# A change to a kernel

A Trainium2 kernel in Tile for eight cores. Each change is traced through the code before it is run; then its result is given, and at the end why.

## The inputs

From the reference program:

~~~python
D_MODEL = 2048
BATCH = 1
SEQ = 512
DEPTH = 1
HEAD_DIM = 128
N_HEADS_A = D_MODEL // 256
N_KV_A = max(1, N_HEADS_A // 4)
N_HEADS_B = D_MODEL // 256
GRID_W = 64
NA_ROWS = 8
NA_COLS = 16
Q_BLOCK = 128
ROPE_THETA = 10000.0
ROPE_AXIS_DIM = HEAD_DIM // 2
D_FF = -(-(8 * D_MODEL) // (3 * 256)) * 256
NORM_EPS = 1e-6
IN_SPLITS = (
    N_HEADS_A * HEAD_DIM,
    N_KV_A * HEAD_DIM,
    N_KV_A * HEAD_DIM,
    N_HEADS_B * HEAD_DIM,
    N_HEADS_B * HEAD_DIM,
    N_HEADS_B * HEAD_DIM,
    D_MODEL,
    D_MODEL,
)
D_IN = sum(IN_SPLITS)
kernel_name = "hybrid_gqa_natten_gated_encoder_block"
_drawn_inputs = setup_float32
def setup_float32(seed: int = 0) -> dict:
    key = jax.random.key(0)
    ks = jax.random.split(key, 20)
    f32 = jnp.float32
    D = D_MODEL
    def w(k, shape, fan_in):
        return jax.random.normal(k, shape, f32) * (fan_in ** -0.5)
    def gain(k, shape):
        return 1.0 + 0.05 * jax.random.normal(k, shape, f32)
    return {
        "x": jax.random.normal(ks[0], (BATCH, SEQ, D), f32),
        "c": jax.random.normal(ks[1], (BATCH, D), f32),
        "w_ada": w(ks[2], (DEPTH, D, 6 * D), D) * 0.5,
        "b_ada": 0.02 * jax.random.normal(ks[3], (DEPTH, 6 * D), f32),
        "norm1_w": gain(ks[4], (DEPTH, D)),
        "w_in": w(ks[5], (DEPTH, D, D_IN), D),
        "q_norm_w": gain(ks[6], (DEPTH, HEAD_DIM)),
        "k_norm_w": gain(ks[7], (DEPTH, HEAD_DIM)),
        "nat_rpb": 0.1 * jax.random.normal(ks[8], (DEPTH, N_HEADS_B, 2 * NA_ROWS - 1, 2 * NA_COLS - 1), f32),
        "w_oa": w(ks[9], (DEPTH, N_HEADS_A * HEAD_DIM, D), N_HEADS_A * HEAD_DIM),
        "w_ob": w(ks[10], (DEPTH, N_HEADS_B * HEAD_DIM, D), N_HEADS_B * HEAD_DIM),
        "w_out": w(ks[11], (DEPTH, D, D), D),
        "norm2_w": gain(ks[12], (DEPTH, D)),
        "w_ffn_gate": w(ks[13], (DEPTH, D, D_FF), D),
        "w_ffn_up": w(ks[14], (DEPTH, D, D_FF), D),
        "w_ffn_down": w(ks[15], (DEPTH, D_FF, D), D_FF),
        "final_w": gain(ks[16], (D,)),
    }
def setup_float32(seed=0):
    import zlib
    import numpy as np
    out = dict(_drawn_inputs(seed))
    spreads = {}
    factors = {'b_ada': 3.074,
     'norm1_w': 8.0,
     'q_norm_w': 8.0,
     'k_norm_w': 8.0,
     'nat_rpb': 8.0,
     'norm2_w': 3.782}
    for name, (base, spread) in spreads.items():
        noise = np.random.default_rng([zlib.crc32(name.encode()), seed]).standard_normal(out[name].shape)
        drawn = base * np.exp(spread * noise) if base else spread * noise
        out[name] = __import__('jax').numpy.asarray(drawn.astype(out[name].dtype))
    for name, factor in factors.items():
        out[name] = (out[name] * factor).astype(out[name].dtype)
    return out
def setup_inputs():
    return {k: jnp.asarray(v).astype(jnp.bfloat16) for k, v in setup_float32(0).items()}
~~~

## The kernel

This version passes the check below. Parts that the changes do not touch are left out, as marked.

~~~python
import numpy as np
import ml_dtypes
import concourse.bass as bass
from concourse import mybir
ALL8 = ("core_a", "core_b", "hbm")
BF = mybir.dt.bfloat16
HF = mybir.dt.float16
F32 = mybir.dt.float32
AF = mybir.ActivationFunctionType
OP = mybir.AluOpType
AX = mybir.AxisListType
EPS = 1e-6
NEG = -1e30
def input_shard_spec():
    return {
        "x": (None, None, ALL8),
        "c": (None, ALL8),
        "w_ada": (None, ALL8, None),
        "norm2_w": (None, ALL8),
        "final_w": (ALL8,),
        "nat_rpb": (None, ALL8, None, None),
        "w_oa": (None, None, ALL8),
# ... lines 23 to 56 left out
def kernel(tc, ins, outs):
    nc = tc.nc
    G = [list(range(8))]
# ... lines 60 to 70 left out
    with (
# ... lines 72 to 74 left out
        tc.tile_pool(name="dr", bufs=1, space=bass.MemoryType.DRAM) as dp,
        tc.manual_schedule(engines={mybir.EngineType.PE, mybir.EngineType.SP, mybir.EngineType.DVE, mybir.EngineType.Activation, mybir.EngineType.Pool}),
    ):
        def mm_ps(name):
            return pp.tile([128, 512], F32, name=name, tag="mm", bufs=4)
        def tr_ps(name, dt=BF):
            return pp.tile([128, 1024], dt, name=name, tag="tr", bufs=2)
        def sm_ps(name):
            return pp.tile([128, 512], F32, name=name, tag="sm", bufs=2)
        def group(*dsts, stream=None):
            cm = tc.collective(replica_groups=G, shared_outs=list(dsts), sems=len(dsts), stream=stream)
            return [cm, cm.__enter__(), 0]
        def send(g, dst, src):
            recv = g[1].sems[g[2]]
            g[2] += 1
            inc = g[1].remote_dma_broadcast_einops(dst, src, remote_sem=recv, repeat="R p f -> S p R f")
            g[1].wait_inc(recv, inc, acquire=[dst])
        def done(g):
            g[0].__exit__(None, None, None)
        def after(dma, src):
            tc.add_manual_dep(dma.ins, src.ins.name, mybir.DependencyInfo(mybir.DependencyClass.Sync, mybir.DependencyReason.DATA), reason="queue order")
        def rsqrt_mean(out_ap, in_ap, inv_n):
            first = nc.vector.tensor_scalar(out=in_ap, in0=in_ap, scalar1=inv_n, scalar2=EPS, op0=OP.mult, op1=OP.add)
            nc.gpsimd.tensor_tensor(out=out_ap, in0=in_ap, in1=mhalf[:, 0:in_ap.shape[1]], op=OP.pow)
            return first
        w_gu = big.tile([128, 16, 1408], BF, name="w_gu", offset=0)
        adaG = big.tile([128, 2, 2048], BF, name="adaG", offset=45056)
        adaS = big.tile([128, 2, 2, 2048], BF, name="adaS", offset=61440)
        w_oab = big.tile([128, 2, 8, 256], BF, name="w_oab", offset=77824)
        w_o = big.tile([128, 16, 256], BF, name="w_o", offset=86016)
        wG = big.tile([128, 2, 16, 256], BF, name="wG", offset=94208)
        ada1 = big.tile([128, 2, 4096], BF, name="ada1", offset=110592)
        wA = big.tile([128, 16, 384], BF, name="wA", offset=126976)
        hT = big.tile([128, 2, 8, 512], HF, name="hT", offset=139264)
        xn = big.tile([128, 4, 256], HF, name="xn", offset=155648)
        hs = [big.tile([128, 2, 256], HF, name=f"hs{h}", offset=157696 + 1024 * h) for h in range(2)]
        hq = big.tile([128, 16, 128], HF, name="hq", offset=166912)
        kvall = big.tile([128, 8, 256], HF, name="kvall", offset=171008)
        c_sb = pool.tile([128, 2], BF, name="c_sb")
        brow = pool.tile([114, 128], BF, name="brow")
        cst = pool.tile([128, 1152], BF, name="cst")
        idf = pool.tile([128, 128], F32, name="idf")
        ident16 = pool.tile([128, 128], HF, name="ident16")
        cs = pool.tile([128, 2, 4, 64], F32, name="cs")
        wqk = pool.tile([128, 256], BF, name="wqk")
        fw = pool.tile([128, 256], BF, name="fw")
        xs = pool.tile([128, 4, 256], BF, name="xs")
        mhalf = pool.tile([128, 16], F32, name="mhalf")
        nc.vector.memset(mhalf[:], -0.5)
        dummy = pool.tile([128, 1], F32, name="dummy")
        nc.scalar.activation(out=dummy[:], in_=mhalf[:, 0:1], func=AF.Silu)
        rt = pool.tile([128, 15], BF, name="rt")
# ... lines 127 to 131 left out
        w_ada = ins["w_ada"][0].rearrange("(p a) n -> p a n", p=128)
        def ld_ada(dst, lo, n=2048):
            return nc.sync.dma_start(out=dst, in_=w_ada[:, :, lo:lo + n])
        for b in range(4):
# ... lines 136 to 147 left out
        ssq = pool.tile([128, 4], F32, name="ssq")
        sq_last = []
        for b in range(4):
            junk = pool.tile([128, 256], BF, name=f"junk{b}", tag="junk", bufs=2)
            sq_last.append(nc.vector.scalar_tensor_tensor(out=junk[:], in0=xs[:, b, :], scalar=1.0, in1=xs[:, b, :], op0=OP.mult, op1=OP.mult, accum_out=ssq[:, b:b + 1]))
        cact = pool.tile([128, 2], HF, name="cact")
# ... lines 154 to 160 left out
        ssqa = pool.tile([128, 8, 4], F32, name="ssqa")
        pall = pool.tile([128, 8, 32], F32, name="pall")
        gA = group(ssqa[:], pall[:], hT[:, 0], hT[:, 1], kvall[:])
        send(gA, ssqa[:], ssq[:])
        nc.scalar.activation(out=dummy[:], in_=mhalf[:, 0:1], func=AF.Sigmoid)
        def modpart(ps, w, j0, lo, n):
            for j in range(n):
                for a in range(2):
                    nc.tensor.matmul(ps[:, j0 + j:j0 + j + 1], lhsT=w[:, a, lo + 128 * j:lo + 128 * j + 128], rhs=cact[:, a:a + 1], start=(a == 0), stop=(a == 1))
        def modown(dst, allp, o, j):
            nc.vector.tensor_reduce(out=dst, in_=allp[:, :, bass.ds(pv_ * 2 + o, 2)].rearrange("p r m -> p m r"), axis=AX.X, op=OP.add)
            nc.vector.tensor_tensor(out=dst, in0=dst, in1=bcol[:, bass.ds(pv_ * 2 + 16 * j, 2)], op=OP.add)
        ms = pool.tile([128, 4], F32, name="ms")
        nc.vector.tensor_reduce(out=ms[:], in_=ssqa[:].rearrange("p r b -> p b r"), axis=AX.X, op=OP.add)
        rs1 = pool.tile([128, 4], F32, name="rs1")
        ms_last = rsqrt_mean(rs1[:], ms[:], 1.0 / 2048)
        ps_n = sm_ps("ps_n")
        bcol = pool.tile([128, 114], F32, name="bcol")
# ... lines 179 to 185 left out
        for h in range(2):
            for m in range(2):
                ptx[h, m] = tr_ps(f"pt_x{h}{m}", HF) if h == 0 else pp.tile([128, 1024], HF, name=f"pt_x{h}{m}", tag="mm", bufs=4)
        def xt(h):
            for m in range(2):
                for b in range(2):
                    nc.tensor.transpose(ptx[h, m][:, 128 * b:128 * b + 128], xn[:, 2 * h + b, 128 * m:128 * m + 128], ident16[:])
            nc.vector.tensor_copy(out=hs[h][:, 0, :], in_=ptx[h, 0][:, 0:256])
            return nc.scalar.copy(out=hs[h][:, 1, :], in_=ptx[h, 1][:, 0:256])
        ps_w = pp.tile([128, 512], F32, name="ps_w", tag="mm", bufs=4)
        def warm_up(n):
            for i in range(n):
                nc.tensor.matmul(ps_w[:, 0:256], lhsT=ident16[:], rhs=xn[:, i % 4, :], start=True, stop=True)
# ... lines 199 to 201 left out
        part = pool.tile([128, 32], F32, name="part")
# ... lines 203 to 210 left out
        ash = pool.tile([128, 32], F32, name="ash")
        nc.vector.tensor_reduce(out=ash[:], in_=pall[:].rearrange("p r j -> p j r"), axis=AX.X, op=OP.add)
        nc.vector.tensor_tensor(out=ash[:], in0=ash[:], in1=bcol[:, 0:32], op=OP.add)
        A1 = pool.tile([128, 16], F32, name="A1")
# ... lines 215 to 223 left out
        def ld(dst, col, w, a0=0, a1=16):
            return nc.sync.dma_start(out=dst, in_=w_in[:, a0:a1, bass.ds(col, w)])
# ... lines 226 to 233 left out
        fl = pool.tile([128, 2], F32, name="fl")
# ... lines 235 to 239 left out
        wB = big.tile([128, 16, 384], BF, name="wB", offset=110592)
        ld(wB[:, :, 0:128], pid * 128 + 1536, 128)
        Mt = dp.tile([8, 128, 8], BF, name="Mt")
        for r in range(8):
            nc.sync.dma_start(out=Mt[r], in_=rt[:, 7 - r:15 - r])
        bt = pool.tile([128, 384], BF, name="bt", tag="bt")
        m_ap = Mt[:]
        warm_up(7)
        def h_rhs(h, k):
            return hT[:, h, k // 2, 256 * (k % 2):256 * (k % 2) + 256]
        def h_tok(b, k):
            o = 256 * (k % 2) + 128 * (b % 2)
            return hT[:, b // 2, k // 2, o:o + 128]
        sg = pool.tile([128, 2, 2, 512], BF, name="sg")
        def gate(g, h, kk=((0, 16),)):
            ps = [mm_ps(f"ps_g{g}{h}{m}") for m in range(2)]
            for k0, k1 in kk:
                for m in range(2):
                    for k in range(k0, k1):
                        nc.tensor.matmul(ps[m][:, 0:256], lhsT=wG[:, g, k, 128 * m:128 * m + 128], rhs=h_rhs(h, k), start=(k == 0), stop=(k == 15))
            for m in range(2):
                nc.scalar.activation(out=sg[:, g, m, 256 * h:256 * h + 256], in_=ps[m][:, 0:256], func=AF.Sigmoid)
# ... lines 262 to 271 left out
        csq = pool.tile([128, 2, 64], F32, name="csq")
        nc.vector.tensor_scalar(out=csq[:, 0], in0=cs[:, 0, bass.ds(qv, 1), :].rearrange("p o d -> p (o d)"), scalar1=fl[:, 0:1], scalar2=fl[:, 1:2], op0=OP.mult, op1=OP.add)
        nc.vector.tensor_scalar(out=csq[:, 1], in0=cs[:, 1, bass.ds(qv, 1), :].rearrange("p o d -> p (o d)"), scalar1=fl[:, 0:1], scalar2=None, op0=OP.mult)
        wq = pool.tile([128, 256], F32, name="wq")
        nc.vector.tensor_scalar(out=wq[:, 128:256], in0=wqk[:, 128:256], scalar1=fl[:, 0:1], scalar2=fl[:, 1:2], op0=OP.mult, op1=OP.add)
        nc.vector.tensor_scalar(out=wq[:, 0:128], in0=wqk[:, 0:128], scalar1=128.0 ** -0.5, scalar2=None, op0=OP.mult)
        ps = mm_ps("ps_kv")
        for k in range(16):
            nc.tensor.matmul(ps[:, 0:256], lhsT=hq[:, k, :], rhs=wA[:, k, 128:384], start=(k == 0), stop=(k == 15))
        kvs = pool.tile([128, 2, 64, 2], HF, name="kvs")
        sqk = pool.tile([128, 2], F32, name="sqk")
        for j in range(2):
            jk = pool.tile([128, 256], BF, name=f"jkk{j}", tag="junk", bufs=2)
            nc.scalar.activation(out=jk[:, 0:128], in_=ps[:, 128 * j:128 * j + 128], func=AF.Square, accum_out=sqk[:, j:j + 1])
        rqk = pool.tile([128, 2], F32, name="rqk")
        rsqrt_mean(rqk[:], sqk[:], 1.0 / 128)
        nc.vector.tensor_scalar(out=rqk[:], in0=rqk[:], scalar1=fl[:, 0:1], scalar2=fl[:, 1:2], op0=OP.mult, op1=OP.add)
        kn = big.tile([128, 2, 64, 2], F32, name="kn", offset=160768)
        k0 = big.tile([128, 2, 64, 2], F32, name="k0", offset=161792)
        k1 = big.tile([128, 2, 64, 2], F32, name="k1", offset=162816)
        for j in range(2):
            nc.vector.scalar_tensor_tensor(out=kn[:, j].rearrange("p a t -> p (a t)"), in0=ps[:, 128 * j:128 * j + 128], scalar=rqk[:, j:j + 1],
                                           in1=wq[:, 128:256], op0=OP.mult, op1=OP.mult)
        nc.vector.tensor_tensor(out=k0[:], in0=kn[:], in1=csq[:, 0].unsqueeze(1).unsqueeze(3).to_broadcast([128, 2, 64, 2]), op=OP.mult)
        for e in range(2):
            nc.vector.tensor_tensor(out=k1[:, :, :, e], in0=kn[:, :, :, 1 - e], in1=csq[:, 1].unsqueeze(1).to_broadcast([128, 2, 64]), op=OP.mult)
        for e in range(2):
            kv_last = nc.vector.tensor_tensor(out=kvs[:, :, :, e], in0=k0[:, :, :, e], in1=k1[:, :, :, e], op=(OP.subtract if e == 0 else OP.add))
        gate(1, 1)
        send(gA, kvall[:], kvs[:].rearrange("p j a t -> p (j a t)"))
        done(gA)
        def nr1(ps_ap, name):
            sq = pool.tile([128, 1], F32, name=f"sq{name}", tag="sq", bufs=3)
            jk = pool.tile([128, 256], BF, name=f"jk{name}", tag="junk", bufs=2)
            nc.scalar.activation(out=jk[:, 0:128], in_=ps_ap, func=AF.Square, accum_out=sq[:])
            rq = pool.tile([128, 1], F32, name=f"rq{name}", tag="rq", bufs=3)
            rsqrt_mean(rq[:], sq[:], 1.0 / 128)
            return ps_ap, rq, name
        def nr2(st, w_ap, c_ap, s_ap):
            ps_ap, rq, name = st
            qn = big.tile([128, 64, 2], F32, name=f"qn{name}", tag="qn", bufs=2, offset=163840)
            nc.vector.scalar_tensor_tensor(out=qn[:].rearrange("p a t -> p (a t)"), in0=ps_ap, scalar=rq[:], in1=w_ap, op0=OP.mult, op1=OP.mult)
            t0 = big.tile([128, 64, 2], F32, name=f"t0{name}", tag="t0", bufs=2, offset=164864)
            t1 = big.tile([128, 64, 2], F32, name=f"t1{name}", tag="t1", bufs=2, offset=165888)
            qr = pool.tile([128, 64, 2], HF, name=f"qr{name}", tag="qr", bufs=5)
            nc.vector.tensor_tensor(out=t0[:], in0=qn[:], in1=c_ap.unsqueeze(2).to_broadcast([128, 64, 2]), op=OP.mult)
            for e in range(2):
                nc.vector.tensor_tensor(out=t1[:, :, e], in0=qn[:, :, 1 - e], in1=s_ap, op=OP.mult)
            for e in range(2):
                nc.vector.tensor_tensor(out=qr[:, :, e], in0=t0[:, :, e], in1=t1[:, :, e], op=(OP.subtract if e == 0 else OP.add))
            return qr[:].rearrange("p a t -> p (a t)")
        qT = pool.tile([128, 512], HF, name="qT")
        qr = []
        st = []
        def q2(b):
            qr.append(nr2(st[b], wq[:, 0:128], cs[:, 0, b, :], cs[:, 1, b, :]))
        for b in range(4):
            ps = mm_ps(f"ps_q{b}")
            for k in range(16):
                nc.tensor.matmul(ps[:, 0:128], lhsT=h_tok(b, k), rhs=wA[:, k, 0:128], start=(k == 0), stop=(k == 15))
            st.append(nr1(ps[:, 0:128], f"q{b}"))
            if b:
                q2(b - 1)
        q2(3)
        wg_d = ins["w_ffn_gate"][0].rearrange("(k p) n -> p k n", p=128)
        wu_d = ins["w_ffn_up"][0].rearrange("(k p) n -> p k n", p=128)
        def ld_g(lo, hi, k0=0, k1=16):
            return nc.sync.dma_start(out=w_gu[:, k0:k1, lo:hi], in_=wg_d[:, k0:k1, lo:hi])
        def ld_u(lo, hi, o=768):
            return nc.sync.dma_start(out=w_gu[:, :, o + lo:o + hi], in_=wu_d[:, :, lo:hi])
        after(ld(wB[:, :, 256:384], pid * 128 + 1536 + 2048, 128), kv_last)
        nc.sync.dma_start(out=w_oab[:, 0], in_=ins["w_oa"][0].rearrange("(h p) n -> p h n", p=128))
        c0 = nc.sync.dma_start(out=w_oab[:, 1], in_=ins["w_ob"][0].rearrange("(h p) n -> p h n", p=128))
        c1 = ld_ada(adaS[:, 1], 8192)
        c2 = ld_ada(adaS[:, 0], 6144)
        after(c2, c0)
        c3 = ld_ada(adaG[:], 4096)
        after(c3, c1)
        nc.scalar.activation(out=dummy[:], in_=mhalf[:, 0:1], func=AF.Exp)
        qkB = pool.tile([128, 2, 512], HF, name="qkB")
        vB = pool.tile([128, 4, 128], BF, name="vB")
        def projB(j, h):
            ps = mm_ps(f"ps_b{j}{h}")
            for k in range(16):
                nc.tensor.matmul(ps[:, 0:256], lhsT=wB[:, k, 128 * j:128 * j + 128], rhs=h_rhs(h, k), start=(k == 0), stop=(k == 15))
            nc.scalar.mul(out=qkB[:, j, 256 * h:256 * h + 256], in_=ps[:, 0:256], mul=(128.0 ** -0.5 if j == 0 else 1.0))
        P = {}
        def rowmax(ps, w, name):
            nm = pool.tile([128, 1], F32, name=f"nm{name}", tag="nm", bufs=4)
            nc.vector.tensor_reduce(out=nm[:], in_=ps[:, 0:w], axis=AX.X, op=OP.max, negate=True)
            P[name] = (ps, nm, w)
        def E(name):
            ps, nm, w = P[name]
            pe = big.tile([128, 512], BF, name=f"pe{name}", tag="pe", bufs=4, offset=156672)
            sm = pool.tile([128, 1], F32, name=f"sm{name}", tag="smx", bufs=4)
            nc.scalar.activation(out=pe[:, 0:w], in_=ps[:, 0:w], func=AF.Exp, bias=nm[:], accum_out=sm[:])
            P[name] = (pe, sm, w)
        def N(name):
            pe, sm, w = P[name]
            ri = pool.tile([128, 1], F32, name=f"ri{name}", tag="ri", bufs=4)
            nc.vector.reciprocal(ri[:], sm[:])
            nc.vector.tensor_scalar(out=pe[:, 0:w], in0=pe[:, 0:w], scalar1=ri[:], scalar2=None, op0=OP.mult)
        KB = [(0, 256, 0), (0, 384, 256), (128, 384, 256), (256, 256, 640)]
        KT = {"A": [[0, 1, 2, 3]] * 4, "B": [[0, 1], [0, 1, 2], [1, 2, 3], [2, 3]]}
        kT = pool.tile([128, 4, 128], HF, name="kT")
        vA = pool.tile([128, 4, 128], HF, name="vA")
        def SA(b):
            ps = mm_ps(f"ps_sa{b}")
            nc.tensor.matmul(ps[:], lhsT=qT[:, 128 * b:128 * b + 128], rhs=kT[:].rearrange("p q t -> p (q t)"), start=True, stop=True)
            rowmax(ps, 512, f"A{b}")
        def SB(b):
            k0, w, o = KB[b]
            ps = mm_ps(f"ps_sb{b}")
            nc.tensor.matmul(ps[:, 0:w], lhsT=qkB[:, 0, 128 * b:128 * b + 128], rhs=qkB[:, 1, k0:k0 + w], start=True, stop=False)
            nc.tensor.matmul(ps[:, 0:w], lhsT=permr, rhs=BM[:, o:o + w], start=False, stop=True)
            sbs[b] = (ps, w)
        sbs = {}
        def MB(b):
            rowmax(*sbs[b], f"B{b}")
        PTs, psy = {}, {}
        def TP(hd, b):
            n = len(KT[hd][b])
            pt = tr_ps(f"pt_{hd}{b}")
            for i in range(n):
                nc.tensor.transpose(pt[:, 128 * i:128 * i + 128], P[f"{hd}{b}"][0][:, 128 * i:128 * i + 128], ident)
            PTs[hd, b] = pt
        def C(hd, b):
            n = len(KT[hd][b])
            PT = big.tile([128, 512], BF, name=f"PT{hd}{b}", tag="PT", bufs=3, offset=160768)
            nc.scalar.copy(out=PT[:, 0:128 * n], in_=PTs[hd, b][:, 0:128 * n])
            PTs[hd, b] = PT
        def PVm(hd, b):
            if b == 0:
                psy[hd] = sm_ps(f"ps_y{hd}")
            v = vA if hd == "A" else vB
            kt = KT[hd][b]
            for i, t in enumerate(kt):
                nc.tensor.matmul(psy[hd][:, 128 * b:128 * b + 128], lhsT=v[:, t, :], rhs=PTs[hd, b][:, 128 * i:128 * i + 128],
                                 start=(i == 0), stop=(i == len(kt) - 1))
        ps_v = []
        def VB(b):
            if b == 0:
                ps_v.append(sm_ps("ps_vb"))
            for k in range(16):
                nc.tensor.matmul(ps_v[0][:, 128 * b:128 * b + 128], lhsT=h_tok(b, k), rhs=wB[:, k, 256:384], start=(k == 0), stop=(k == 15))
        def VC(b):
            nc.vector.tensor_copy(out=vB[:, b - 1:b + 1].rearrange("p b d -> p (b d)"), in_=ps_v[0][:, 128 * b - 128:128 * b + 128])
        yA = pool.tile([128, 512], BF, name="yA")
        yB = pool.tile([128, 512], BF, name="yB")
        yAall = big.tile([128, 8, 512], BF, name="yAall", offset=94208)
        yBall = big.tile([128, 8, 512], BF, name="yBall", offset=102400)
        MP = [(0, 128), (128, 256), (256, 512)]
        mall = [big.tile([128, 8, 2 * (t1 - t0)], BF, name=f"mall{t0}", offset=122880 + 32 * t0) for t0, t1 in MP]
        pall2 = pool.tile([128, 8, 48], F32, name="pall2")
# ... lines 426 to 428 left out
        krv = big.tile([128, 4, 128], HF, name="krv", offset=55296)
        nc.vector.tensor_copy(out=krv[:], in_=kvall[:, 0:4, bass.ds(kvv * 128, 128)])
        nc.vector.tensor_copy(out=vA[:], in_=kvall[:, 4:8, bass.ds(kvv * 128, 128)])
        pt = tr_ps("pt_q", HF)
        for b in range(4):
            nc.tensor.transpose(pt[:, 128 * b:128 * b + 128], qr[b], ident16[:])
        nc.vector.tensor_copy(out=qT[:], in_=pt[:, 0:512])
        pt = tr_ps("pt_k", HF)
        for b in range(4):
            nc.tensor.transpose(pt[:, 128 * b:128 * b + 128], krv[:, b, :], ident16[:])
        nc.vector.tensor_copy(out=kT[:].rearrange("p q t -> p (q t)"), in_=pt[:, 0:512])
        projB(1, 0)
        BM = big.tile([128, 896], BF, name="BM", offset=53248)
# ... lines 442 to 450 left out
        N("A1")
        TP("A", 0)
        SA(2)
        SA(3)
        C("A", 0)
        TP("A", 1)
        E("A2")
        C("A", 1)
        E("A3")
        VB(0)
        SB(0)
        SB(1)
        PVm("A", 0)
        PVm("A", 1)
        N("A2")
        N("A3")
        MB(0)
        MB(1)
        TP("A", 2)
        C("A", 2)
        part2 = pool.tile([128, 48], F32, name="part2")
        def mod2(w, o):
            ps = mm_ps(f"ps_mod{o}")
            modpart(ps, w, 0, 0, 16)
            nc.vector.tensor_copy(out=part2[:, o:o + 16], in_=ps[:, 0:16])
        TP("A", 3)
        C("A", 3)
        E("B0")
        E("B1")
        VB(1)
        N("B0")
        VC(1)
        N("B1")
        mod2(adaS[:, 1], 0)
        SB(2)
        SB(3)
        MB(2)
        MB(3)
        PVm("A", 2)
        PVm("A", 3)
        yA_last = nc.scalar.copy(out=yA[:], in_=psy["A"][:])
        send(gB, yAall[:], yA[:])
        after(ld_u(640, 704, 64), yA_last)
        zall = [big.tile([128, 8, 516], BF, name=f"zall{h}", offset=139264 + 8256 * h) for h in range(2)]
        TP("B", 0)
        C("B", 0)
        E("B2")
# ... lines 498 to 500 left out
        N("B3")
        TP("B", 1)
        C("B", 1)
        PVm("B", 0)
        VB(3)
        VC(3)
        TP("B", 2)
        C("B", 2)
        mod2(adaS[:, 0], 16)
        PVm("B", 1)
        TP("B", 3)
        C("B", 3)
        PVm("B", 2)
        PVm("B", 3)
        g12 = pool.tile([128, 512], F32, name="g12")
        yB_last = nc.scalar.copy(out=yB[:], in_=psy["B"][:])
        send(gB, yBall[:], yB[:])
        after(nc.sync.dma_start(out=w_o[:], in_=ins["w_out"][0].rearrange("(k p) n -> p k n", p=128)), yB_last)
        psA = [mm_ps(f"ps_mA{m}") for m in range(2)]
        tA = big.tile([128, 2, 512], BF, name="tA", offset=110592)
        for m in range(2):
            for h in range(2):
                for k in range(8):
                    nc.tensor.matmul(psA[m][:, 256 * h:256 * h + 256], lhsT=w_oab[:, 0, k, 128 * m:128 * m + 128],
                                     rhs=yAall[:, k, 256 * h:256 * h + 256], start=(k == 0), stop=(k == 7))
            nc.vector.tensor_tensor(out=tA[:, m, :], in0=psA[m][:], in1=sg[:, 0, m, :], op=OP.mult)
            if m == 0:
                mod2(adaG, 32)
        m_last = []
        for i, (t0, t1) in enumerate(MP):
            w = t1 - t0
            mT = big.tile([128, 2, w], BF, name=f"mT{i}", offset=112640 + 4 * t0)
            for m in range(2):
                psB = mm_ps(f"ps_mB{i}{m}")
                for k in range(8):
                    nc.tensor.matmul(psB[:, 0:w], lhsT=w_oab[:, 1, k, 128 * m:128 * m + 128], rhs=yBall[:, k, t0:t1], start=(k == 0), stop=(k == 7))
                tB = big.tile([128, 256], BF, name=f"tB{i}{m}", tag="tBb", bufs=2, offset=114688)
                nc.vector.tensor_tensor(out=tB[:, 0:w], in0=psB[:, 0:w], in1=sg[:, 1, m, t0:t1], op=OP.mult)
                ml = nc.vector.tensor_tensor(out=mT[:, m, :], in0=tB[:, 0:w], in1=tA[:, m, t0:t1], op=OP.add)
            m_last.append(ml)
            send(gB, mall[i][:], mT[:].rearrange("p m t -> p (m t)"))
            if i == 0:
                send(gB, pall2[:], part2[:])
        A2 = pool.tile([128, 2], F32, name="A2")
        g1c = pool.tile([128, 2], F32, name="g1c")
        modown(A2[:], pall2, 0, 4)
        nc.vector.scalar_tensor_tensor(out=A2[:], in0=A2[:], scalar=1.0, in1=bcol[:, 112:114], op0=OP.add, op1=OP.mult)
        modown(g1c[:], pall2, 32, 2)
        sh2 = pool.tile([128, 2], F32, name="sh2")
        modown(sh2[:], pall2, 16, 3)
        after(ld_g(0, 256, 0, 8), m_last[2])
        done(gB)
        gZ = group(zall[0][:], zall[1][:], stream="z")
        def g1row():
            psg = sm_ps("ps_g12")
            for m in range(2):
                nc.tensor.matmul(psg[:, 128 * m:128 * m + 128], lhsT=g1c[:, m:m + 1].to_broadcast([128, 128]), rhs=idf[:], start=True, stop=True)
            nc.scalar.copy(out=g12[:, 0:256], in_=psg[:, 0:256])
        x1 = big.tile([128, 4, 256], F32, name="x1", offset=164864)
        zs = [big.tile([128, 2, 258], BF, name=f"zs{h}", offset=168960 + 1056 * h) for h in range(2)]
        pso, x1bs = {}, {}
        z_last = {}
        z_sq = {}
        def O(b, mid=None, at=11):
            ps = mm_ps(f"ps_o{b}")
            h, bb = b // 2, b % 2
            for k in range(16):
                mt = mall[min(b, 2)]
                o = 128 * (k % 2) if b < 2 else 256 * (k % 2) + 128 * bb
                nc.tensor.matmul(ps[:, 0:256], lhsT=mt[:, k // 2, o:o + 128], rhs=w_o[:, k, :], start=(k == 0), stop=(k == 15))
                if k == at and mid is not None:
                    mid()
            tt = pool.tile([128, 256], F32, name=f"tt{b}", tag="tB", bufs=2)
            nc.vector.tensor_tensor(out=tt[:], in0=ps[:, 0:256], in1=g12[:, 0:256], op=OP.mult)
            x1b = big.tile([128, 256], BF, name=f"x1b{b}", tag="x1b", bufs=2, offset=171072)
            nc.vector.tensor_tensor(out=x1b[:], in0=tt[:], in1=xs[:, b, :], op=OP.add)
            jk = pool.tile([128, 256], BF, name=f"jo{b}", tag="junk", bufs=2)
            with nc.allow_low_precision(reason="engine sums in fp32; partial sums travel as bf16"):
                z_sq[b] = nc.scalar.activation(out=jk[:], in_=x1b[:], func=AF.Square, accum_out=zs[h][:, bb, 257:258])
            x1bs[b] = (x1b, tt)
        def ZT(b):
            h, bb = b // 2, b % 2
            pt = tr_ps(f"pt_z{b}")
            for m in range(2):
                nc.tensor.transpose(pt[:, 128 * m:128 * m + 128], x1bs[b][0][:, 128 * m:128 * m + 128], ident)
            for m in range(2):
                z_last[b] = nc.vector.tensor_scalar(out=zs[h][:, m, 128 * bb:128 * bb + 128], in0=pt[:, 128 * m:128 * m + 128], scalar1=A2[:, m:m + 1], scalar2=None, op0=OP.mult)
        def XK(b):
            nc.vector.tensor_tensor(out=x1[:, b, :], in0=x1bs[b][1][:], in1=xs[:, b, :], op=OP.add)
        r2ws = {}
        def RST(h):
            m2 = pool.tile([128, 2], F32, name=f"m2{h}")
            zv = zall[h][:].rearrange("p r (b c) -> p b r c", b=2)[:, :, :, 257]
            nc.vector.tensor_reduce(out=m2[:], in_=zv, axis=AX.X, op=OP.add)
            r2 = pool.tile([128, 2], F32, name=f"r2{h}")
            rsqrt_mean(r2[:], m2[:], 1.0 / 2048)
            r2w = big.tile([128, 2, 128], F32, name=f"r2w{h}", tag="r2w", offset=78336)
            nc.vector.tensor_copy(out=r2w[:], in_=r2[:].unsqueeze(2).to_broadcast([128, 2, 128]))
            r2ws[h] = (r2w, big.tile([128, 256], F32, name=f"rsb{h}", offset=79360 + 1024 * h))
        def RSB(h):
            r2w, rb = r2ws[h]
            ps_r = sm_ps(f"ps_r{h}")
            for bb in range(2):
                nc.tensor.matmul(ps_r[:, 128 * bb:128 * bb + 128], lhsT=r2w[:, bb, :], rhs=idf[:], start=True, stop=True)
            nc.vector.tensor_copy(out=rb[:], in_=ps_r[:, 0:256])
        O(0, g1row)
        O(1, lambda: ZT(0))
        for h in range(2):
            nc.vector.tensor_copy(out=zs[h][:, :, 256], in_=sh2[:])
        def z0():
            ZT(1)
            send(gZ, zall[0][:], zs[0][:].rearrange("p m t -> p (m t)"))
            XK(0)
            XK(1)
        O(2, z0, 8)
        O(3)
        ZT(2)
        XK(2)
        after(ld_g(0, 256, 8, 16), z_last[1])
        ld_u(0, 256)
        ld_g(256, 704)
        ld_u(256, 640)
        nc.sync.dma_start(out=fw[:], in_=ins["final_w"][:].partition_broadcast(128))
        nc.scalar.activation(out=dummy[:], in_=mhalf[:, 0:1], func=AF.Silu)
        bias = pool.tile([128, 11], F32, name="bias")
        hp_last = {}
        def gemm(h, n, ps=None, k0=0, k1=16):
            if ps is None:
                ps = mm_ps(f"ps_f{h}{n}")
            w = 257 if h == 0 else 256
            for k in range(k0, k1):
                o = 258 * (k % 2)
                nc.tensor.matmul(ps[:, 0:w], lhsT=w_gu[:, k, 128 * n:128 * n + 128], rhs=zall[h][:, k // 2, o:o + w], start=(k == 0), stop=(k == 15))
            return ps
        def cbias(h, n, ps):
            if h == 0:
                nc.vector.tensor_copy(out=bias[:, n:n + 1], in_=ps[:, 256:257])
        pend = []
        def tail(h, hp):
            ps_s = sm_ps(f"ps_s{h}")
            ub, sl = pend.pop()
            nc.tensor.matmul(ps_s[:, 0:256], lhsT=mv[:, 0, :], rhs=ub[:], start=True, stop=True)
            nc.tensor.matmul(ps_s[:, 256:512], lhsT=mv[:, 1, :], rhs=sl[:], start=True, stop=True)
            s2 = big.tile([128, 256], F32, name=f"s2{h}", tag="s2", offset=81920)
            nc.scalar.copy(out=s2[:], in_=ps_s[:, 256:512])
            hp_last[h, 2] = nc.vector.tensor_tensor(out=hp[:, 1, :], in0=ps_s[:, 0:256], in1=s2[:], op=OP.mult)
        def gev(h, j, pg):
            rb = r2ws[h][1]
            tg = big.tile([128, 256], F32, name=f"tg{h}{j}", tag="tg", bufs=2, offset=71680)
            cbias(h, j, pg)
            nc.vector.tensor_tensor(out=tg[:], in0=pg[:, 0:256], in1=rb[:], op=OP.mult)
            if j < 5:
                sl = big.tile([128, 256], F32, name=f"sl{h}{j}", tag="sl", bufs=3, offset=82944)
            else:
                sl = big.tile([128, 256], BF, name=f"sb{h}", tag="sb", offset=81408)
            nc.scalar.activation(out=sl[:], in_=tg[:], func=AF.Silu, bias=bias[:, j:j + 1])
            if j == 5:
                ub = big.tile([128, 256], BF, name=f"ub{h}", tag="ub", offset=77824)
                nc.vector.tensor_scalar(out=ub[:], in0=tg[:], scalar1=bias[:, j:j + 1], scalar2=None, op0=OP.add)
                pend.append((ub, sl))
            return sl
        def uev(h, j, pu, sl, hp):
            rb = r2ws[h][1]
            cbias(h, 6 + j, pu)
            tu = big.tile([128, 256], F32, name=f"tu{h}{j}", tag="tu", bufs=2, offset=75776)
            nc.vector.tensor_tensor(out=tu[:], in0=pu[:, 0:256], in1=rb[:], op=OP.mult)
            hp_last[h, j // 2] = nc.vector.scalar_tensor_tensor(out=hp[:, j % 2, :], in0=tu[:], scalar=bias[:, 6 + j:7 + j], in1=sl[:], op0=OP.add, op1=OP.mult)
        def FF(h, j, hp, mid=None):
            pg = gemm(h, j)
            if mid is not None:
                mid()
            if h == 1 and j == 0:
                pu = gemm(h, 6)
                RSB(1)
            sl = gev(h, j, pg)
            if j < 5:
                if j:
                    pu = gemm(h, 6 + j)
                uev(h, j, pu, sl, hp)
        adaG2 = big.tile([128, 2, 2048], BF, name="adaG2", offset=86016)
        Gt = dp.tile([2, 128], F32, name="Gt")
        pall4 = pool.tile([128, 8, 16], F32, name="pall4")
        def g2part():
            ps = sm_ps("ps_g2")
            modpart(ps, adaG2, 0, 0, 16)
            part4 = pool.tile([128, 16], F32, name="part4")
            nc.vector.tensor_copy(out=part4[:], in_=ps[:, 0:16])
            send(gC, pall4[:], part4[:])
        def g2row():
            g2c = pool.tile([128, 2], F32, name="g2c")
            modown(g2c[:], pall4, 0, 5)
            with nc.allow_non_contiguous_dma("small"):
                nc.sync.dma_start(out=Gt[:].rearrange("m p -> p m"), in_=g2c[:])
            g_ap = Gt[:]
            nc.sync.dma_start(out=g12[:, 256:512], in_=bass.AP(tensor=g_ap.tensor, offset=g_ap.offset, ap=[[0, 128], [1, 256]]))
        w_d = big.tile([128, 8, 5, 256], BF, name="w_d", offset=45056)
        w_dt = big.tile([128, 4, 256], BF, name="w_dt", offset=65536)
        mv = big.tile([128, 2, 128], BF, name="mv", offset=67584)
        wd = ins["w_ffn_down"][0].rearrange("(r n) d -> n r d", r=8)
        def zt3():
            ZT(3)
            send(gZ, zall[1][:], zs[1][:].rearrange("p m t -> p (m t)"))
            done(gZ)
            XK(3)
            par = pid % 2
            nc.sync.dma_start(out=mv[:], in_=mv_d[bass.ds(par, 1), :, :, :].rearrange("o p s c -> (o p) s c"))
        def newhp(h, p):
            return big.tile([128, 2, 256], BF, name=f"hp{h}{p}", tag="hp", bufs=2, offset=69632)
        def sendhp(h, p, hp):
            send(gC, hid[h][p][:], hp[:].rearrange("p q t -> p (q t)"))
        def ld_d(j):
            return nc.sync.dma_start(out=w_d[:, :, j, :], in_=wd[128 * j:128 * j + 128])
        hp = newhp(0, 0)
        RST(0)
        pg0 = gemm(0, 0, None, 0, 8)
        pg1 = gemm(0, 1, None, 0, 8)
        zt3()
        gemm(0, 0, pg0, 8)
        hid = [[big.tile([128, 8, 512], BF, name=f"hid{h}{p}", offset=(94208 + 8192 * (3 * h + p) if 3 * h + p < 5 else 156672))
                for p in range(3)] for h in range(2)]
        gC = group(*[hid[h][p][:] for h in range(2) for p in range(3)], pall4[:])
        gemm(0, 1, pg1, 8)
        RSB(0)
        pu0 = gemm(0, 6)
        sl = gev(0, 0, pg0)
        uev(0, 0, pu0, sl, hp)
        sl = gev(0, 1, pg1)
        uev(0, 1, gemm(0, 7), sl, hp)
        sendhp(0, 0, hp)
        after(ld_d(0), hp_last[0, 0])
        ld_d(1)
        hp = newhp(0, 1)
        hp2 = newhp(0, 2)
        sl2 = gev(0, 2, gemm(0, 2))
        sl3 = gev(0, 3, gemm(0, 3))
        sl4 = gev(0, 4, gemm(0, 4))
        uev(0, 2, gemm(0, 8), sl2, hp)
        uev(0, 3, gemm(0, 9), sl3, hp)
        RST(1)
        sendhp(0, 1, hp)
        after(ld_d(2), hp_last[0, 1])
        ld_d(3)
        gev(0, 5, gemm(0, 5))
        pu = gemm(0, 10)
        tail(0, hp2)
        uev(0, 4, pu, sl4, hp2)
        sendhp(0, 2, hp2)
        after(ld_ada(adaG2[:], 10240), hp_last[0, 2])
        ld_d(4)
        wd2 = ins["w_ffn_down"][0].rearrange("(i u n) d -> u n i d", u=2, n=704)
        for u in range(2):
            nc.sync.dma_start(out=w_dt[64 * u:64 * u + 64], in_=wd2[u, 640:704])
        hp = newhp(1, 0)
        FF(1, 0, hp)
        FF(1, 1, hp)
        sendhp(1, 0, hp)
        tsum = [None, None]
        def TS(h):
            tsum[h] = big.tile([128, 4, 256], BF, name=f"tsum{h}", offset=168960 + 2112 * h)
            v = hid[h][2][:].rearrange("p (i u) (j t) -> p i u j t", u=2, j=2)
            nc.vector.tensor_tensor(out=tsum[h][:], in0=v[:, :, 0, 1, :], in1=v[:, :, 1, 1, :], op=OP.add)
        TS(0)
        hp = newhp(1, 1)
        FF(1, 2, hp)
        g2part()
        FF(1, 3, hp)
        sendhp(1, 1, hp)
        g2row()
        hp3 = newhp(1, 2)
        FF(1, 5, hp3)
        FF(1, 4, hp3, lambda: tail(1, hp3))
        sendhp(1, 2, hp3)
        done(gC)
        ov = out[0].rearrange("(r c) d -> c r d", r=8)
        psd = {}
        def D(b, c0=0, c1=256):
            h, bb = b // 2, b % 2
            ps = mm_ps(f"ps_d{b}{c0}")
            n = 0
            for j in range(5):
                for r in range(8):
                    o = 256 * (j % 2) + 128 * bb
                    nc.tensor.matmul(ps[:, 0:c1 - c0], lhsT=hid[h][j // 2][:, r, o:o + 128], rhs=w_d[:, r, j, c0:c1], start=(n == 0), stop=False)
                    n += 1
            for i in range(4):
                nc.tensor.matmul(ps[:, 0:c1 - c0], lhsT=tsum[h][:, i, 128 * bb:128 * bb + 128], rhs=w_dt[:, i, c0:c1], start=False, stop=(i == 3))
            psd[b, c0] = ps
        fsq = pool.tile([128, 4, 2], F32, name="fsq")
        def X(b, c0=0, c1=256, i=0):
            w = c1 - c0
            tt = pool.tile([128, 256], F32, name=f"td{b}{c0}", tag="tB", bufs=2)
            nc.vector.tensor_tensor(out=tt[:, 0:w], in0=psd[b, c0][:, 0:w], in1=g12[:, 256 + c0:256 + c1], op=OP.mult)
            nc.vector.tensor_tensor(out=tt[:, 0:w], in0=tt[:, 0:w], in1=x1[:, b, c0:c1], op=OP.add)
            fx = big.tile([128, 256], BF, name=f"fx{b}{c0}", tag="fx", bufs=3, offset=24832)
            jk = pool.tile([128, 256], BF, name=f"jf{b}{c0}", tag="junk", bufs=2)
            nc.scalar.activation(out=jk[:, 0:w], in_=tt[:, 0:w], func=AF.Square, accum_out=fsq[:, b, i:i + 1])
            fx_last[b, c0] = nc.vector.tensor_tensor(out=fx[:, 0:w], in0=tt[:, 0:w], in1=fw[:, c0:c1], op=OP.mult)
            return fx
        eps_t = pool.tile([128, 1], F32, name="eps_t")
# ... lines 800 to 803 left out
        def FA(b, n=1):
            mf = pool.tile([128, 2], F32, name=f"mf{b}")
            nc.vector.tensor_reduce(out=mf[:, 0:1], in_=fqa[b][:], axis=AX.XY, op=OP.add)
            nc.scalar.activation(out=mf[:, 1:2], in_=mf[:, 0:1], func=AF.Sqrt, scale=1.0 / 2048, bias=eps_t[:])
            rfs[b] = pool.tile([128, 1], F32, name=f"rf{b}")
            nc.vector.reciprocal(rfs[b][:], mf[:, 1:2])
        def FB(b, srcs, dm):
            ot = big.tile([128, 8, 256], BF, name=f"ot{b}", tag="ot", bufs=4, offset=28672)
            for s, lo, hi, r0, r1, eng in srcs:
                src, dst = s[:, r0:r1, :], ot[:, r0:r1, lo:hi]
                if eng == 0:
                    nc.vector.tensor_scalar(out=dst, in0=src, scalar1=rfs[b][:], scalar2=None, op0=OP.mult)
                else:
                    nc.scalar.activation(out=dst, in_=src, func=AF.Copy, scale=rfs[b][:])
            ots[b] = ot
            FD(b, dm)
        ots = {}
        def FD(b, dm):
            ov_b = ov[16 * b:16 * b + 16].rearrange("c r (e d) -> c r e d", e=8)
            return [eng.dma_start(out=ov_b[:, :, lo:hi], in_=ots[b][:, lo:hi]) for eng, lo, hi in dm]
        fas = [big.tile([128, 8, 256], BF, name=f"fa{b}", offset=4096 * b) for b in range(3)]
        fa3t = big.tile([128, 8, 256], BF, name="fa3", offset=12288)
        fa3 = [fa3t[:, :, 0:192], fa3t[:, :, 192:256]]
        fqa = [big.tile([128, 8, 2 if b == 3 else 1], F32, name=f"fqa{b}", offset=16384 + 64 * b) for b in range(4)]
        gD = group(*([f[:] for f in fas] + fa3 + [f[:] for f in fqa]))
        def FS(b):
            return [(fas[b], 0, 256, 0, 6, 0), (fas[b], 0, 256, 6, 8, 1)]
        def send_pair(b, fx):
            send(gD, fqa[b][:], fsq[:, b, 0:1])
            send(gD, fas[b][:], fx[:])
        def send_half(i, fx):
            send(gD, fa3[i], fx[:, 0:192 if i == 0 else 64])
# ... lines 836 to 865 left out
~~~

## The check

Each version is built for the chip and then run in the instruction-level simulator with its race detector on. The run must end, and the outputs must be finite and agree with the reference within bounds. A version can fail by a data race, a semaphore race, a deadlock, NaN or inf, wrong values, a read of memory that it has not written, or a refusal by the build. The simulator fills memory that was never written with NaN and refuses most reads of bytes that still belong to an earlier tile. Tile gives a tile its slot at its first write; tiles of one tag take their slots in the order in which the code first writes them, while other ready work may be reordered; a deadlock over slots is found when the kernel is built. The race detector takes semaphore waits and drains, with what follows from them, as order. Queue order serves between TensorE's matmuls and transposes, except in the row-tile case below; on another engine it does not order a compute instruction's write after an earlier compute instruction's read, whatever the distance. It also counts as data races, when nothing orders them, two engines on one PSUM bank and 32-partition quadrant, reads included; two matmuls from different row tiles of one tiling mode into one bank and quadrant; and two Pool instructions in which different Q7 cores both read or both write the same 16 partitions, the cores being counted from each operand's start partition. A wait on an engine's compute instruction covers its earlier compute instructions. Most reads of SBUF or PSUM bytes last written under another tensor's name are refused, padding included.

## Change 1, to the kernel above

~~~diff
--- before.py
+++ after.py
@@ -337,8 +337,8 @@
         wu_d = ins["w_ffn_up"][0].rearrange("(k p) n -> p k n", p=128)
         def ld_g(lo, hi, k0=0, k1=16):
             return nc.sync.dma_start(out=w_gu[:, k0:k1, lo:hi], in_=wg_d[:, k0:k1, lo:hi])
-        def ld_u(lo, hi, o=768):
-            return nc.sync.dma_start(out=w_gu[:, :, o + lo:o + hi], in_=wu_d[:, :, lo:hi])
+        def ld_u(lo, hi, o=768, k0=0, k1=16):
+            return nc.sync.dma_start(out=w_gu[:, k0:k1, o + lo:o + hi], in_=wu_d[:, k0:k1, lo:hi])
         after(ld(wB[:, :, 256:384], pid * 128 + 1536 + 2048, 128), kv_last)
         nc.sync.dma_start(out=w_oab[:, 0], in_=ins["w_oa"][0].rearrange("(h p) n -> p h n", p=128))
         c0 = nc.sync.dma_start(out=w_oab[:, 1], in_=ins["w_ob"][0].rearrange("(h p) n -> p h n", p=128))
@@ -469,10 +469,14 @@
         TP("A", 2)
         C("A", 2)
         part2 = pool.tile([128, 48], F32, name="part2")
-        def mod2(w, o):
+        def mod2(w, o, between=None):
             ps = mm_ps(f"ps_mod{o}")
-            modpart(ps, w, 0, 0, 16)
+            modpart(ps, w, 0, 0, 8)
+            if between is not None:
+                between()
+            modpart(ps, w, 8, 1024, 8)
             nc.vector.tensor_copy(out=part2[:, o:o + 16], in_=ps[:, 0:16])
+        mod2(adaS[:, 1], 0)
         TP("A", 3)
         C("A", 3)
         E("B0")
@@ -481,7 +485,6 @@
         N("B0")
         VC(1)
         N("B1")
-        mod2(adaS[:, 1], 0)
         SB(2)
         SB(3)
         MB(2)
@@ -491,7 +494,7 @@
         yA_last = nc.scalar.copy(out=yA[:], in_=psy["A"][:])
         send(gB, yAall[:], yA[:])
         after(ld_u(640, 704, 64), yA_last)
-        zall = [big.tile([128, 8, 516], BF, name=f"zall{h}", offset=139264 + 8256 * h) for h in range(2)]
+        zall = [big.tile([128, 2, 8, 260] if h == 0 else [128, 8, 512 + 4], BF, name=f"zall{h}", offset=139264 + 8320 * h) for h in range(2)]
         TP("B", 0)
         C("B", 0)
         E("B2")
@@ -506,10 +509,11 @@
         VC(3)
         TP("B", 2)
         C("B", 2)
-        mod2(adaS[:, 0], 16)
-        PVm("B", 1)
-        TP("B", 3)
-        C("B", 3)
+        def vb1():
+            PVm("B", 1)
+            TP("B", 3)
+            C("B", 3)
+        mod2(adaS[:, 0], 16, vb1)
         PVm("B", 2)
         PVm("B", 3)
         g12 = pool.tile([128, 512], F32, name="g12")
@@ -543,21 +547,24 @@
                 send(gB, pall2[:], part2[:])
         A2 = pool.tile([128, 2], F32, name="A2")
         g1c = pool.tile([128, 2], F32, name="g1c")
+        sh2 = pool.tile([128, 2], F32, name="sh2")
+        modown(g1c[:], pall2, 32, 2)
         modown(A2[:], pall2, 0, 4)
         nc.vector.scalar_tensor_tensor(out=A2[:], in0=A2[:], scalar=1.0, in1=bcol[:, 112:114], op0=OP.add, op1=OP.mult)
-        modown(g1c[:], pall2, 32, 2)
-        sh2 = pool.tile([128, 2], F32, name="sh2")
         modown(sh2[:], pall2, 16, 3)
         after(ld_g(0, 256, 0, 8), m_last[2])
         done(gB)
-        gZ = group(zall[0][:], zall[1][:], stream="z")
+        gZ = group(zall[0][:, 0], zall[0][:, 1], zall[1][:], stream="z")
         def g1row():
             psg = sm_ps("ps_g12")
             for m in range(2):
                 nc.tensor.matmul(psg[:, 128 * m:128 * m + 128], lhsT=g1c[:, m:m + 1].to_broadcast([128, 128]), rhs=idf[:], start=True, stop=True)
             nc.scalar.copy(out=g12[:, 0:256], in_=psg[:, 0:256])
         x1 = big.tile([128, 4, 256], F32, name="x1", offset=164864)
-        zs = [big.tile([128, 2, 258], BF, name=f"zs{h}", offset=168960 + 1056 * h) for h in range(2)]
+        zs = [big.tile([128, 2, 2, 130] if h == 0 else [128, 2, 258], BF, name=f"zs{h}", offset=168960 + 1056 * h) for h in range(2)]
+        for b in range(2):
+            nc.vector.tensor_copy(out=zs[0][:, b, :, 128], in_=sh2[:])
+        nc.vector.tensor_copy(out=zs[1][:, :, 256], in_=sh2[:])
         pso, x1bs = {}, {}
         z_last = {}
         z_sq = {}
@@ -576,7 +583,7 @@
             nc.vector.tensor_tensor(out=x1b[:], in0=tt[:], in1=xs[:, b, :], op=OP.add)
             jk = pool.tile([128, 256], BF, name=f"jo{b}", tag="junk", bufs=2)
             with nc.allow_low_precision(reason="engine sums in fp32; partial sums travel as bf16"):
-                z_sq[b] = nc.scalar.activation(out=jk[:], in_=x1b[:], func=AF.Square, accum_out=zs[h][:, bb, 257:258])
+                z_sq[b] = nc.scalar.activation(out=jk[:], in_=x1b[:], func=AF.Square, accum_out=zs[0][:, bb, 0, 129:130] if h == 0 else zs[1][:, bb, 257:258])
             x1bs[b] = (x1b, tt)
         def ZT(b):
             h, bb = b // 2, b % 2
@@ -584,13 +591,13 @@
             for m in range(2):
                 nc.tensor.transpose(pt[:, 128 * m:128 * m + 128], x1bs[b][0][:, 128 * m:128 * m + 128], ident)
             for m in range(2):
-                z_last[b] = nc.vector.tensor_scalar(out=zs[h][:, m, 128 * bb:128 * bb + 128], in0=pt[:, 128 * m:128 * m + 128], scalar1=A2[:, m:m + 1], scalar2=None, op0=OP.mult)
+                z_last[b] = nc.vector.tensor_scalar(out=zs[0][:, bb, m, 0:128] if h == 0 else zs[1][:, m, 128 * bb:128 * bb + 128], in0=pt[:, 128 * m:128 * m + 128], scalar1=A2[:, m:m + 1], scalar2=None, op0=OP.mult)
         def XK(b):
             nc.vector.tensor_tensor(out=x1[:, b, :], in0=x1bs[b][1][:], in1=xs[:, b, :], op=OP.add)
         r2ws = {}
         def RST(h):
             m2 = pool.tile([128, 2], F32, name=f"m2{h}")
-            zv = zall[h][:].rearrange("p r (b c) -> p b r c", b=2)[:, :, :, 257]
+            zv = zall[0][:, :, :, 129] if h == 0 else zall[1][:].rearrange("p r (b c) -> p b r c", b=2)[:, :, :, 257]
             nc.vector.tensor_reduce(out=m2[:], in_=zv, axis=AX.X, op=OP.add)
             r2 = pool.tile([128, 2], F32, name=f"r2{h}")
             rsqrt_mean(r2[:], m2[:], 1.0 / 2048)
@@ -604,21 +611,23 @@
                 nc.tensor.matmul(ps_r[:, 128 * bb:128 * bb + 128], lhsT=r2w[:, bb, :], rhs=idf[:], start=True, stop=True)
             nc.vector.tensor_copy(out=rb[:], in_=ps_r[:, 0:256])
         O(0, g1row)
-        O(1, lambda: ZT(0))
-        for h in range(2):
-            nc.vector.tensor_copy(out=zs[h][:, :, 256], in_=sh2[:])
-        def z0():
-            ZT(1)
-            send(gZ, zall[0][:], zs[0][:].rearrange("p m t -> p (m t)"))
+        def z0(b):
+            ZT(b)
+            send(gZ, zall[0][:, b], zs[0][:, b].rearrange("p m t -> p (m t)"))
+        def z01():
+            z0(1)
             XK(0)
             XK(1)
-        O(2, z0, 8)
+        O(1, lambda: z0(0))
+        O(2, z01, 8)
         O(3)
         ZT(2)
         XK(2)
         after(ld_g(0, 256, 8, 16), z_last[1])
-        ld_u(0, 256)
-        ld_g(256, 704)
+        for k0 in (0, 8):
+            ld_u(0, 256, 768, k0, k0 + 8)
+        for k0 in (0, 8):
+            ld_g(256, 704, k0, k0 + 8)
         ld_u(256, 640)
         nc.sync.dma_start(out=fw[:], in_=ins["final_w"][:].partition_broadcast(128))
         nc.scalar.activation(out=dummy[:], in_=mhalf[:, 0:1], func=AF.Silu)
@@ -627,14 +636,19 @@
         def gemm(h, n, ps=None, k0=0, k1=16):
             if ps is None:
                 ps = mm_ps(f"ps_f{h}{n}")
-            w = 257 if h == 0 else 256
+            w = 258 if h == 0 else 256
             for k in range(k0, k1):
-                o = 258 * (k % 2)
-                nc.tensor.matmul(ps[:, 0:w], lhsT=w_gu[:, k, 128 * n:128 * n + 128], rhs=zall[h][:, k // 2, o:o + w], start=(k == 0), stop=(k == 15))
+                if h == 0:
+                    o = 130 * (k % 2)
+                    rhs = zall[0][:, :, k // 2, o:o + 129]
+                else:
+                    o = 258 * (k % 2)
+                    rhs = zall[1][:, k // 2, o:o + 256]
+                nc.tensor.matmul(ps[:, 0:w], lhsT=w_gu[:, k, 128 * n:128 * n + 128], rhs=rhs, start=(k == 0), stop=(k == 15))
             return ps
         def cbias(h, n, ps):
             if h == 0:
-                nc.vector.tensor_copy(out=bias[:, n:n + 1], in_=ps[:, 256:257])
+                nc.vector.tensor_copy(out=bias[:, n:n + 1], in_=ps[:, 128:129])
         pend = []
         def tail(h, hp):
             ps_s = sm_ps(f"ps_s{h}")
@@ -644,11 +658,13 @@
             s2 = big.tile([128, 256], F32, name=f"s2{h}", tag="s2", offset=81920)
             nc.scalar.copy(out=s2[:], in_=ps_s[:, 256:512])
             hp_last[h, 2] = nc.vector.tensor_tensor(out=hp[:, 1, :], in0=ps_s[:, 0:256], in1=s2[:], op=OP.mult)
+        def tv(h, ps):
+            return ps[:, 0:258].rearrange("p (b t) -> p b t", b=2)[:, :, 0:128] if h == 0 else ps[:, 0:256].rearrange("p (b t) -> p b t", b=2)
         def gev(h, j, pg):
             rb = r2ws[h][1]
             tg = big.tile([128, 256], F32, name=f"tg{h}{j}", tag="tg", bufs=2, offset=71680)
             cbias(h, j, pg)
-            nc.vector.tensor_tensor(out=tg[:], in0=pg[:, 0:256], in1=rb[:], op=OP.mult)
+            nc.vector.tensor_tensor(out=tg[:].rearrange("p (b t) -> p b t", b=2), in0=tv(h, pg), in1=rb[:].rearrange("p (b t) -> p b t", b=2), op=OP.mult)
             if j < 5:
                 sl = big.tile([128, 256], F32, name=f"sl{h}{j}", tag="sl", bufs=3, offset=82944)
             else:
@@ -663,7 +679,7 @@
             rb = r2ws[h][1]
             cbias(h, 6 + j, pu)
             tu = big.tile([128, 256], F32, name=f"tu{h}{j}", tag="tu", bufs=2, offset=75776)
-            nc.vector.tensor_tensor(out=tu[:], in0=pu[:, 0:256], in1=rb[:], op=OP.mult)
+            nc.vector.tensor_tensor(out=tu[:].rearrange("p (b t) -> p b t", b=2), in0=tv(h, pu), in1=rb[:].rearrange("p (b t) -> p b t", b=2), op=OP.mult)
             hp_last[h, j // 2] = nc.vector.scalar_tensor_tensor(out=hp[:, j % 2, :], in0=tu[:], scalar=bias[:, 6 + j:7 + j], in1=sl[:], op0=OP.add, op1=OP.mult)
         def FF(h, j, hp, mid=None):
             pg = gemm(h, j)
@@ -721,19 +737,25 @@
         gC = group(*[hid[h][p][:] for h in range(2) for p in range(3)], pall4[:])
         gemm(0, 1, pg1, 8)
         RSB(0)
-        pu0 = gemm(0, 6)
+        def halves(*ns):
+            ps = [gemm(0, n, None, 0, 8) for n in ns]
+            for n, p in zip(ns, ps):
+                yield gemm(0, n, p, 8)
+        g = halves(6, 7)
+        pu0 = next(g)
         sl = gev(0, 0, pg0)
         uev(0, 0, pu0, sl, hp)
         sl = gev(0, 1, pg1)
-        uev(0, 1, gemm(0, 7), sl, hp)
+        uev(0, 1, next(g), sl, hp)
         sendhp(0, 0, hp)
         after(ld_d(0), hp_last[0, 0])
         ld_d(1)
         hp = newhp(0, 1)
         hp2 = newhp(0, 2)
-        sl2 = gev(0, 2, gemm(0, 2))
-        sl3 = gev(0, 3, gemm(0, 3))
-        sl4 = gev(0, 4, gemm(0, 4))
+        g = halves(2, 3, 4)
+        sl2 = gev(0, 2, next(g))
+        sl3 = gev(0, 3, next(g))
+        sl4 = gev(0, 4, next(g))
         uev(0, 2, gemm(0, 8), sl2, hp)
         uev(0, 3, gemm(0, 9), sl3, hp)
         RST(1)
~~~

### Trace

1. The hunks in order.
 - `ld_u` gains `k0, k1`, defaults 0 and 16; `w_gu` only.
 - `mod2` splits `modpart` into j 0–7 and 8–15 with an optional call between; `mod2(adaS[:, 1], 0)` moves ahead of `TP("A", 3)`; tags `mm` and `tr`.
 - `zall[0]` becomes [128, 2, 8, 260], and `zall[1]` moves to 139264 + 8320.
 - `mod2(adaS[:, 0], 16, vb1)` takes `PVm("B", 1)`, `TP("B", 3)`, `C("B", 3)` inside.
 - The `modown` calls are reordered, and `gZ` has three destinations.
 - `zs[0]` becomes [128, 2, 2, 130], and the `sh2` copies move up.
 - `accum_out`, `ZT` and `RST` follow the new layout.
 - `z0(b)` sends each 128-token block separately.
 - The `ld_u` and `ld_g` loads are split by k.
 - `gemm`, `cbias`, `gev` and `uev` use 258 columns with view `tv`.
 - `halves` runs first k halves of several gemms before their second halves.

2. `ld_u` and the load splits. `ld_u(640, 704, 64)` still means o=64 with k 0:16. The loop issues k 0:8 and 8:16 for `lo=0, hi=256, o=768`, then the same two ranges for `ld_g(256, 704)`. Together each pair covers the former region exactly, so nothing in `w_gu` is left out.

3. `mod2`. The first call writes columns 0–7 from lo 0, up to 128·7+128 = 1024. The second starts at `j0=8, lo=1024` and ends at 2048. Each column is a closed pair (`start=(a == 0)`, `stop=(a == 1)`), so a later start in the bank, which clears only bits, damages no finished column. `adaG` is passed whole and is indexed `w[:, a, ...]`, as before.

4. Can the earlier `mod2(adaS[:, 1], 0)` deadlock over `mm`, with four slots? The printed order before it is SA(2), SA(3), SB(0), SB(1). The fifth tile takes the slot of SA(2), whose last reader is `E("A2")`, already earlier in the code. SB(2) then takes SA(3)'s slot, freed by `E("A3")`; SB(3) needs one more, at the latest SB(0)'s, freed by `E("B0")`, which precedes it in the code and waits on no later TensorE work. No cycle arises. The weights come from `c1`, issued long before.

5. `vb1`. While `ps_mod16` is half filled, TensorE runs PVm B1 into `psy["B"]` (tag `sm`) and transposes into a `tr` tile. The `tr` slot for B3 needs `C("B", 1)`, which is earlier. The Vector copy of `ps_mod16` follows both halves. Different banks are involved, so no pairing of engines in one bank appears.

6. Space for `zall`. `zall[0]` is 2·8·260·2 = 8320 bytes, 139264 to 147584. `zall[1]` is 8256 bytes, 147584 to 155840. `pe` starts at 156672, so the tail lies over `hT` (ending 155648) and the start of `xn`, as the previous tail at 155776 did. Both are dead: `xn` was last printed as read in `warm_up`, and `hT` in VB(3), far ahead of gZ.

7. `gZ` counts. `sems=len(dsts)` is 3 and the sends are z0(0), z0(1) and `zt3`, in the order of the destinations. The waits use one receive semaphore each. `done(gZ)` still follows the last send. Each destination [128, 8, 260] is matched by a source of 2·130 = 260 columns.

8. `modown` order. `g1c`, `A2` and `sh2` are independent, all from `pall2`. The new `sh2` copies stand after `modown(sh2[:], ...)`, so the source is written first, and they go to `zs[0][:, b, :, 128]` for b = 0, 1 and to `zs[1][:, :, 256]`.

9. Which bytes of `zs[0]` are written before its sends? Per block b there are two rows m of 130 elements.
 - `ZT(b)` writes `zs[0][:, bb, m, 0:128]` for m = 0, 1.
 - The `sh2` copy writes `[:, b, :, 128]`, both m.
 - `accum_out=zs[0][:, bb, 0, 129:130]` writes element 129 of m = 0 only.
 That leaves `zs[0][:, b, 1, 129]`. In the old layout the sum for bb sat at `zs[h][:, bb, 257:258]`, where bb ran over both rows, so all 2·258 elements were covered. Now bb selects the block, and the row index is the constant 0.

10. Does the send touch the gap? `send(gZ, zall[0][:, b], zs[0][:, b].rearrange("p m t -> p (m t)"))` reads all 260 elements, among them m = 1, t = 129, element 259. For b = 0 that is byte 168960 + 518 = 169478; for b = 1 it is 168960 + 520 + 518 = 169998.

11. Who last wrote those bytes? `hq` lies at 166912 with 16·128·2 = 4096 bytes, ending at 171008, so both are inside it, and `hq` was filled for `ps_kv`. `x1` ends at 164864 + 4096 = 168960, short of them; `zs[1]` starts at 170016, past them. No printed line writes them under the name `zs0`, and no lines are left out between the creation of `zs` and the two sends. The first z0(0) read therefore takes bytes of an earlier tensor, which the check refuses, padding included. Had the bytes never been written, the read would be at fault all the same.

12. Would the values matter later? `gemm` takes `o:o + 129` with o = 0 or 130, which stops at element 258, and `RST` reads element 129 only. The padding 259 is never used in arithmetic, so no NaN or wrong sum would come from it. The refusal concerns the DMA's read alone.

13. The new gemm layout. `rhs=zall[0][:, :, k // 2, o:o + 129]` is 2 × 129 = 258 columns; 258 fp32 are 1032 bytes, inside a 2 KiB bank. The 3-D moving operand steps 8·260 elements between blocks along one partition, with partitions from dim 0, which the Trainium skill's SBUF page allows. Whether the builder wants output and moving shapes to match dim for dim is not shown; the count matches. Column 128 is block 0's shift product, which `cbias` reads; `tv` drops columns 128 and 257.

14. `halves`. `halves(6, 7)` holds pg0, pg1, f06 and f07: four `mm` slots. `halves(2, 3, 4)` takes pg0's, pg1's and f06's slots, released by gev 0, gev 1 and `uev(0, 0, ...)`, all written earlier and needing only finished groups. Open groups lie in different banks, so one group's start clears no other's bits. Three `next` calls match three yields.

15. Weighing. One fault is certain on every schedule: the first per-block send reads `zs[0][:, 0, 1, 129]`, which no instruction has written under that name and which still holds `hq` bytes. The only competing doubt is the builder's view of the 258-column operand shapes, with nothing printed against it. The forecast is a refused read of another tile's data at the z0(0) broadcast.

Verdict before the run: it reads memory that it has not written, or goes out of bounds (chance of passing: 6 in 100).

### Result

The version read memory that it had not written, or went out of bounds.

~~~text
concourse.bass_interp.WorkerFailure: Worker process crashed during simulation: 2 (exit code 1), 3 (exit code 1), 4 (exit code 1), 5 (exit code 1), 6 (exit code 1), 7 (exit code 1), 8 (exit code 1)
Worker 2 raised RuntimeError: Attempt to read data for sbuf tensor zs0_1268 (id: 161) accessed memory that's potentially conflicting with
- hq_119 (line 111, id: 18)
(The other workers' errors are in this exception's `raised`, and on stderr.)
~~~

## Trying a fix

Steps 9 to 11 found this: in worker 2's `zs0_1268` (id 161) the unwritten elements `zs[0][:, b, 1, 129]`, bytes 169478 and 169998, still belong to `hq_119` (id 18). The repair must write each before its own block's broadcast; beside the `sh2` copies, one write covers both.

~~~diff
--- before.py
+++ after.py
@@ -566,4 +566,5 @@
             nc.vector.tensor_copy(out=zs[0][:, b, :, 128], in_=sh2[:])
         nc.vector.tensor_copy(out=zs[1][:, :, 256], in_=sh2[:])
+        nc.vector.memset(zs[0][:, :, 1, 129], 0.0)
         pso, x1bs = {}, {}
         z_last = {}
~~~

With the memset, every one of the 2 × 2 × 130 elements of `zs[0]` is written under its own name before its send, and `zs[1]` was already covered by its two sums. No slot, byte range or semaphore count changes, and no arithmetic reads element 259. What remains is whatever the crash hid: the 258-column moving operand with two block dimensions in the simulator, and the new per-block receives. Chance of passing: 88 in 100.

The patched version passed the check.

The run confirms that with both gaps written the sends read only bytes of `zs[0]`, and that no second fault was hidden behind the crash; the patched version was not run on a chip. The patch cures the read and gives up nothing of the change: both per-block sends and the 258-column layout stay. It adds one small Vector write of padding. No output depends on those elements, so the memset meets the check's rule on reads and changes no result. `zs[1]` needs none, since its two sums fill column 257 of both rows.

## Why change 1 failed

The deciding rule comes from the check: most reads of SBUF or PSUM bytes last written under another tensor's name are refused, padding included. Before the change `bb` was the row index in `zs[h][:, bb, 257:258]`, so the two sums completed both rows. A chip would probably be unharmed (not run): the stale element lands at index 259 of each received block, which neither `gemm` nor `RST` reads.

The trace in hindsight. Steps 9 to 11 decided it, and they hold: the writers of each element, the 260-element send, and `hq` underneath. The patched version settles the doubt of step 13: the 258-column operand against a flat output builds and runs in the simulator. Step 6's claim that `hT` and `xn` are dead leaned partly on unprinted lines.

To carry over. When a tile that is sent or otherwise read whole is given a new layout, list the writer of every element of the slice that is read; an accumulator column indexed by block in the old rows may leave a gap once the block becomes its own dimension.
